# A change to a kernel

A Trainium2 kernel in raw Bass. Each change is traced through the code before it is run; then its result is given, and at the end why.

## The inputs

From the reference program:

~~~python
D_MODEL = 2048
BATCH = 1
SEQ = 1024
DEPTH = 1
DEC_BATCH = 1
DEC_SEQ = 64
PAST_LEN = 128
CHUNK = 64
D_SSM = D_MODEL // 2
D_ATT = D_MODEL // 2
D_INNER = D_SSM + D_ATT
SSM_GROUP = 16
N_GROUPS = D_SSM // SSM_GROUP
STATE_DIM = 64
HEAD_DIM = 128
N_HEADS = D_ATT // HEAD_DIM
Q_BLOCK = 128
D_PROJ = 2 * D_SSM + 4 * D_ATT + N_HEADS
EPS = 1e-6
F_BIAS_INIT = 3.0
DT_MIN = 0.001
DT_MAX = 0.1
kernel_name = "hymba_s5_fox_streaming_encoder"
~~~

The reference program's inputs, by name, type and shape:

~~~text
x_prompt: float32 [1, 1024, 2048]
x_sample: float32 [1, 64, 2048]
cache_k: float32 [1, 1, 128, 8, 128]
cache_v: float32 [1, 1, 128, 8, 128]
cache_logf: float32 [1, 1, 128, 8]
state_ssm_re: float32 [1, 1, 64, 64]
state_ssm_im: float32 [1, 1, 64, 64]
norm_gain: float32 [1, 2048]
w_in: float32 [1, 2048, 6152]
b_f: float32 [1, 8]
q_norm_gain: float32 [1, 128]
k_norm_gain: float32 [1, 128]
ssm_log_dt: float32 [1, 64]
ssm_a_re: float32 [1, 64, 64]
ssm_a_im: float32 [1, 64, 64]
ssm_b_re: float32 [1, 64, 64, 16]
ssm_b_im: float32 [1, 64, 64, 16]
ssm_c_re: float32 [1, 64, 16, 64]
ssm_c_im: float32 [1, 64, 16, 64]
ssm_d: float32 [1, 64, 16]
w_glu: float32 [1, 1024, 1024]
b_glu: float32 [1, 1024]
ssm_out_norm: float32 [1, 1024]
att_out_norm: float32 [1, 1024]
w_out: float32 [1, 2048, 2048]
~~~

## The kernel

This version passes the check below. Parts that the changes do not touch are left out, as marked.

~~~python
import math
from contextlib import ExitStack
import concourse.bass as bass
import concourse.mybir as mybir
D_MODEL, SEQ, DEC, PAST = 2048, 1024, 64, 128
D_SSM = D_ATT = 1024
NH, HD = 8, 128
NG, GC, NP = 64, 16, 64
D_PROJ = 2 * D_SSM + 4 * D_ATT + NH
EPS = 1e-6
P = 128
TOK = SEQ + DEC
KT = D_MODEL // P
TT = SEQ // P + 1
# ... lines 15 to 20 left out
PIECE = 2
# ... lines 22 to 26 left out
CW = 384
COLS = ((0, CW), (CW, CW), (2 * CW, TOK - 2 * CW))
# ... lines 29 to 31 left out
def build_kernel(nc, x_prompt, x_sample, cache_k, cache_v, cache_logf, state_ssm_re, state_ssm_im,
# ... lines 33 to 40 left out
    V, S, G, T = nc.vector, nc.scalar, nc.gpsimd, nc.tensor
# ... lines 42 to 54 left out
    def pool_of(stack):
        def sb(name, shape, dt=f32):
            return stack.enter_context(nc.sbuf_tensor(name, shape, dt))
# ... lines 58 to 65 left out
        def then(self, ins):
            self.eng.wait_ge(self.sem, self.step(ins))
# ... lines 68 to 80 left out
    ys_s = scratch("ys_s", [D_SSM, TOK])
# ... lines 82 to 85 left out
    with ctx:
        sb = pool_of(ctx)
        ident = sb("ident", [P, P])
        identb = sb("identb", [P, P], bf16)
        maskb = sb("maskb", [P, P], bf16)
        ones = sb("ones", [P, P])
# ... lines 92 to 98 left out
        GB = ctx.enter_context(nc.psum_tensor("GB", [P, 3 * 512], f32))
        TB = ctx.enter_context(nc.psum_tensor("TB", [P, 5 * 512], f32))
        def group(bank, b, p=slice(0, P)):
            return bank[p, 512 * b:512 * b + COLS[b][1]]
        def cols(a, b):
            return a[:, COLS[b][0]:COLS[b][0] + COLS[b][1]]
        def halves(bank, a, p=slice(0, P)):
            return ((bank[p, 0:1024].rearrange("p (b c) -> p b c", b=2)[:, :, 0:CW],
                     a[:, 0:2 * CW].rearrange("p (b c) -> p b c", b=2)), (group(bank, 2, p), cols(a, 2)))
        class Weights:
# ... lines 109 to 118 left out
            def split_hi(self, m, s, loads):
                S.wait_ge(self.w_in[s % RAW], 16 * loads)
                S.wait_ge(self.mm, m + 1)
                S.copy(whi[:, s % SPL], wraw[:, s % RAW]).then_inc(self.hi, 1)
# ... lines 123 to 148 left out
        with ExitStack() as st:
# ... lines 150 to 193 left out
            with nc.Block() as block:
                @block.sync
                def _(sp):
# ... lines 197 to 199 left out
                    sp.dma_start(gain[:], norm_gain[0:1, :].to_broadcast([P, D_MODEL])).then_inc(ld_gain, 16)
# ... lines 201 to 212 left out
                    for i, a in enumerate((ssm_c_re, ssm_c_im)):
                        for q in range(4):
                            for g in range(2):
                                src = a[0].rearrange("(q r g) c p -> q g r c p", q=4, g=2)[q, g]
                                sp.dma_start(cin[:, 4 * i + q, g * NP:(g + 1) * NP],
                                             src).then_inc(ld_c, 16)
# ... lines 219 to 225 left out
                    for m in range(1, TT):
                        if m >= 2:
                            sp.wait_ge(x_t, 4 * (m - 1))
                        src = x_prompt[0, m * P:(m + 1) * P] if m < TT - 1 else x_sample[0]
                        sp.dma_start(xt[0:rows[m], m % 2], src).then_inc(ld_x[m % 2], 16)
                    sp.wait_ge(e["t_ev"], 2)
                    sp.dma_start(logf_prompt[0, 0].rearrange("(m p) h -> p m h", p=P), lt[:, 0:TT - 1]).then_inc(e["out"], 16)
                    sp.dma_start(logf_sample[0, 0], lt[0:DEC, TT - 1]).then_inc(e["out"], 16)
# ... lines 234 to 240 left out
                def _(pool):
# ... lines 242 to 252 left out
                    G.tensor_copy(identb[:], ident[:]).then_inc(ident_done, 1)
                @block.scalar
                def _(act):
                    act.wait_ge(ident_done, 2)
                    o = Order(act, "act_order")
                    def x_square(m):
# ... lines 259 to 267 left out
                        S.activation(ssq[0:n, m, 2:3], ssq[0:n, m, 0:1], ACT.Sqrt).then_inc(sqrt_done, 1)
# ... lines 269 to 294 left out
                def _(pe):
# ... lines 296 to 303 left out
                    def tiles(m):
# ... lines 305 to 339 left out
                    ins.then_inc(e["t_mm"], 1)
                @block.vector
                def _(dve):
# ... lines 343 to 382 left out
                    V.tensor_copy(pin[:, 2].rearrange("r (g p) -> r g p", g=2),
                                  ldt[:].unsqueeze(2).to_broadcast([32, 2, NP])).then_inc(dt_bc, 1)
# ... lines 385 to 491 left out
                    dve.wait_ge(e["t_mm"], 1)
                    V.tensor_copy(lt[:, 0:TT - 1], TB[:, 0:64].rearrange("p (m h) -> p m h", h=NH)).then_inc(e["t_ev"], 1)
                    V.tensor_copy(lt[0:DEC, TT - 1], TB[0:DEC, 64:72]).then_inc(e["t_ev"], 1)
                    V.tensor_copy(lfs[:, 0:PAST], TB[0:NH, 512:512 + PAST]).then_inc(e["cum"], 1)
                    V.tensor_copy(lfs[:, PAST:], fx[:, SEQ:TOK]).then_inc(e["cum"], 1)
                    dve.wait_ge(e["one"], 1)
                    V.tensor_tensor_scan(cum[:, 0:SEQ], one8, fx[:, 0:SEQ], 0.0, ALU.mult, ALU.add).then_inc(e["cum"], 1)
                    dve.wait_ge(e["cum"], 3)
                    V.tensor_tensor_scan(cum[:, SEQ:], one8[:, 0:PAST + DEC], lfs, 0.0, ALU.mult, ALU.add).then_inc(e["cum"], 1)
# ... lines 501 to 516 left out
        with ExitStack() as st:
# ... lines 518 to 565 left out
            with nc.Block() as block:
# ... lines 567 to 589 left out
                def _(act):
# ... lines 591 to 596 left out
                    def take_u(tile, ready, count):
                        act.wait_ge(W.done[0], tile + 1)
                        S.copy(cols(UZ, 0), group(GB, 0)).then_inc(e["ga"], 1)
                        act.wait_ge(W.mm, ready)
                        S.copy(cols(UZ, 2), group(GB, 2)).then_inc(e["ga"], count)
                    def body(j, at, last):
                        for s in range(HP if last else 0, NPC):
                            m = number(j, s)
                            if s == at["first"]:
                                act.wait_ge(e["ls_mm"], j + 1)
                                S.copy(LS[:, 0:4], TB[:, 0:512].rearrange("p (a b) -> p a b", a=4)).then_inc(e["ls_act"], 1)
                            if s == HP - 1:
                                take_u(2 * j + 1, W.multiplied(m), 1)
                            if s == NPC - 1:
# ... lines 611 to 613 left out
                                for b in range(3):
# ... lines 615 to 618 left out
                                    S.activation(cols(zs, b), group(GB, b), ACT.Silu).then_inc(e["ga"], 1)
# ... lines 620 to 661 left out
                            if s == at["y"]:
                                act.wait_ge(e["y_mm"], j + 1)
                                S.copy(Y[:, 0:3], TB[:, 3 * 512:3 * 512 + 3 * SC].rearrange("p (g c) -> p g c", g=3))
                                S.copy(Y[:, 6:8], TB[:, 0:2 * SC].rearrange("p (g c) -> p g c", g=2)).then_inc(e["y_act"], 1)
# ... lines 666 to 671 left out
                            if s == at["z"]:
# ... lines 673 to 680 left out
                                act.dma_start(zg_s[ds(j * P, P), :], U[:, 0:TOK]).then_inc(e["zg_out"], 16)
# ... lines 682 to 702 left out
                def _(dve):
# ... lines 704 to 736 left out
                    def take_u(tile):
                        dve.wait_ge(W.done[1], tile + 1)
                        V.tensor_copy(cols(UZ, 1), group(GB, 1)).then_inc(e["gd"], 1)
# ... lines 740 to 837 left out
                def _(pool):
                    o = Order(pool, "pool_ssm")
                    PO = 32
                    def prepare(j):
# ... lines 842 to 851 left out
                        G.tensor_tensor(GR[:, 1], GT[:, 0], GT[:, 1], ALU.add).then_inc(e["g_ready"], 1)
# ... lines 853 to 872 left out
                    def scan(j):
# ... lines 874 to 877 left out
                        G.tensor_tensor(M2[:, 1], SS[:, 1], th, ALU.mult).then_inc(e["m2_done"], 1)
                        pool.wait_ge(e["scan_done"], 2 * j + 1)
                        G.tensor_tensor(M2[:, 0], M1[:, 0], th, ALU.mult).then_inc(e["p2_done"], 1)
                        pool.wait_ge(e["p1_done"], j + 1)
                        h4 = lambda t, i, g: t[g * NP:(g + 1) * NP, i].rearrange("p (q c) -> p q c", q=4)
                        G.tensor_tensor(H[0:NP, 0::2, 1:HC], h4(SS, 0, 0), h4(M2, 1, 0), ALU.add).then_inc(e["h_pool"], 1)
# ... lines 884 to 892 left out
                def _(pe):
                    pe.wait_ge(e["zero_done"], 3)
                    W.credit("pe")
                    def body(j, at, last):
                        for s in range(HP if last else 0, NPC):
# ... lines 898 to 965 left out
                            if s == at["yt"]:
                                pe.wait_ge(e["y_act"], j + 1)
                                pe.wait_ge(e["y_dve"], j + 1)
                                for g in range(8):
                                    T.transpose(TB[:, 512 + g * P:512 + (g + 1) * P], Y[:, g, 0:NB], ident[:])
                                    ins = T.transpose(TB[0:NBS, 3 * 512 + g * P:3 * 512 + (g + 1) * P], Y[:, g, NB + 1:SC], ident[:])
                                ins.then_inc(e["yt_mm"], 1)
                            if s == at["z"]:
                                pe.wait_ge(e["yt_act"], j + 1)
                                pe.wait_ge(e["yt_dve"], j + 1)
                                for t in range(L):
                                    T.transpose(TB[:, 512 + t * P:512 + (t + 1) * P], UC[:, t * P:(t + 1) * P], ident[:])
                                for t in range(L):
                                    ins = T.transpose(TB[:, t * NBS:(t + 1) * NBS], UCS[0:NBS, t * P:(t + 1) * P],
                                                      ident[0:NBS, 0:NBS])
                                ins.then_inc(e["z_mm"], 1)
                                pe.wait_ge(e["fb_ready"], j + 1)
                                T.transpose(TB[0:16, 4 * 512:4 * 512 + P], FB[:], ident[:]).then_inc(e["fin_mm"], 1)
# ... lines 984 to 989 left out
        SQ, SQA = sb("SQ", [P, TOK]), sb("SQA", [P, TOK])
        with ExitStack() as st:
            sbp = pool_of(st)
            QR, KR, VR, ZR = (sbp(n, [P, TOK]) for n in ("QR", "KR", "VR", "ZR"))
            QN, KN = sbp("QN", [P, TOK]), sbp("KN", [P, TOK])
            VT = sbp("VT", [P, TT, P])
            KO = sbp("KO", [P, TT, P])
            NCB = sbp("NCB", [P, CT])
            PR = sbp("PR", [P, SEQ])
            PT = sbp("PT", [P, SEQ])
# ... lines 1000 to 1005 left out
            names = ("ga", "gd", "sq", "ss_mm", "rt", "qn_r", "qn", "kn", "kpt_mm", "kpt", "s_mm", "nmx", "exp", "pn",
                     "pt_mm", "pt_act", "pt_dve", "o_mm", "y", "v_mm", "v_act", "v_dve", "k_mm", "k_act", "k_dve",
                     "in", "zhi", "zlo", "zs_in", "sig", "y1", "yg", "sqg", "sqs", "ys_out", "k_out", "v_out", "y_out", "ysq", "sqa", "init", "qg", "rr")
            e = {n: sem("att_" + n) for n in names}
            KG = D_SSM // P
            GP = KG // PIECE
            ZH, ZL = XH[:, 0:KG], XL[:, 0:KG]
            YH, YL = XH, XL
            SG, QG, ZG, ZS = QR, KR, VR, KO[:].rearrange("p m d -> p (m d)")[:, 0:TOK]
# ... lines 1015 to 1021 stand in the diff
            NCH = D_MODEL // P
            HPC = KG // PIECE
            NPO = 2 * HPC
            GLU0 = NH * NPC
            OUT0 = GLU0 + KG * GP
# ... lines 1027 to 1033 stand in the diff
                return OUT0 + n * NPO + s
            def out_k(s):
                return KG + PIECE * s if s < HPC else PIECE * (s - HPC)
            def raw(slot):
# ... lines 1038 to 1044 left out
            SS_AT = {9: (0, 4), 20: (1, 7)}
            RT_AT = {9: 0, 20: 1}
            REC = 8
            REC_AT = ((11, 12, 13, 14, 15, 16, 17, 18), (22, 22, 23, 23, 25, 25, 26, 26))
# ... lines 1049 to 1057 stand in the diff
                return ROWS[at.index(s)], at.index(s)
            with nc.Block() as block:
                @block.sync
                def _(sp):
                    with sp.Fori(0, NH) as h:
                        for s in range(NPC):
                            col = h * P + 2 * D_SSM + D_ATT * (s // 8)
                            W.load(sp, h * NPC + s, s, col, PIECE * (s % 8))
                    def glu_piece(s):
                        W.load(sp, GLU0 + s, s, s // GP * P, PIECE * (s % GP), w_glu_v)
# ... lines 1068 to 1070 left out
                    def load_ya(k):
                        sp.wait_ge(W.mm, W.multiplied(GLU0 - NPC // 4 + (KG + k) // PIECE))
                        sp.wait_ge(e["y_out"], 16 * (k + 1))
                        sp.dma_start(raw(XL[:, KG + k]), ya_s[k * P:(k + 1) * P, :]).then_inc(yain[k], 16)
                    def load_ys(k):
                        sp.wait_ge(W.mm, W.multiplied(OUT0 - GP + k // PIECE))
                        sp.wait_ge(e["ys_out"], 16 * (k + 1))
                        sp.dma_start(raw(XL[:, k]), ys_s[k * P:(k + 1) * P, :]).then_inc(ysin[k], 16)
# ... lines 1079 to 1084 left out
                    for s in range(RAW, KG * GP):
                        glu_piece(s)
                        if s - RAW < KG - 1:
                            load_ya(s - RAW)
                    for s in range(NPO):
                        out_load(0, s)
                        if s >= HPC:
                            for k in range(PIECE * (s - HPC), min(PIECE * (s - HPC + 1), KG - 1)):
# ... lines 1093 to 1097 left out
                def _(pool):
                    G.memset(SQA[:], 0.0).then_inc(e["init"], 1)
                    pool.wait_ge(e["init"], 1)
                    def part(h, gemm, att, ha):
                        if att:
                            pool.wait_ge(e["y"], NR * (ha + 1))
                            stand(pool, "pool")
                            if gemm:
                                pool.dma_start(ya_s[ds(ha * P, P), :], ZR[:]).then_inc(e["y_out"], 16)
                            pool.wait_ge(e["ysq"], ha + 1)
                            G.tensor_tensor(SQA[:], SQA[:], (SQ if gemm else QG)[:], ALU.add).then_inc(e["sqa"], 1)
                            pool.wait_ge(e["sqa"], ha + 1)
                        if gemm:
# ... lines 1111 to 1114 left out
                            G.tensor_copy(QN[:], QR[:]).then_inc(e["qn"], 1)
# ... lines 1116 to 1119 left out
                            for dst, src in ((CK[:], cache_k[0, 0]), (CV[:], cache_v[0, 0])):
                                pool.dma_start(dst, src.rearrange("t h d -> t (h d)")[:, ds(h * P, P)]).then_inc(e["in"], 16)
                            pool.dma_start(NCB[:], nc_s[ds(h, 1), :].to_broadcast([P, CT])).then_inc(e["in"], 16)
                            for n, src, po, so in (("v", VT, v_prompt, v_sample), ("k", KO, k_prompt, k_sample)):
# ... lines 1124 to 1126 left out
                                pool.dma_start(po[0, 0].rearrange("(m p) h d -> p m (h d)", p=P)[:, :, ds(h * P, P)],
                                               src[:, 0:TT - 1]).then_inc(e[n + "_out"], 16)
                                pool.dma_start(so[0, 0].rearrange("p h d -> p (h d)")[:, ds(h * P, P)],
                                               src[0:DEC, TT - 1]).then_inc(e[n + "_out"], 16)
                    part(0, True, False, None)
                    with pool.Fori(1, NH) as h:
# ... lines 1133 to 1156 stand in the diff
                        if turn is not None:
                            pool.wait_ge(f[f"o_out{b}"], 32 * turn)
                            stand(pool, "pool")
                        pool.dma_start(XO[b][:, 0:TT - 1], x_prompt[0].rearrange("(m p) n -> p m n", p=P)[:, :, ds(n * P, P)]
# ... lines 1161 to 1166 stand in the diff
                    def store(n, b):
                        pool.wait_ge(f["add"], 2 * n + 2)
                        stand(pool, "pool")
                        pool.dma_start(y_prompt[0].rearrange("(m p) n -> p m n", p=P)[:, :, ds(n * P, P)], XO[b][:, 0:TT - 1]
# ... lines 1171 to 1178 stand in the diff
                        for b in range(2):
                            store(2 * i + b, b)
                            residual(2 * i + b + 2, b, i + 1)
                            join(2 * i + b + 1, 1 - b)
# ... lines 1183 to 1188 left out
                def _(act):
# ... lines 1190 to 1194 left out
                    def square_glu(n):
                        act.wait_ge(e["yg"], n + 1)
                        if n:
                            act.wait_ge(e["sqs"], n)
                        if n == KG - 1:
                            act.wait_ge(e["sqa"], NH)
                        S.activation(QG[:], SG[:], ACT.Square).then_inc(e["sqg"], 1)
                    def split_z(k):
                        act.wait_ge(zin[k], 16)
                        S.copy(ZH[:, k], raw(XL[:, k])).then_inc(e["zhi"], 1)
                    def split_ya(k):
                        if k < KG - 1:
                            act.wait_ge(yain[k], 16)
                            S.activation(YH[:, KG + k], raw(XL[:, KG + k]), ACT.Copy, scale=vec[:, 24 + k:25 + k]).then_inc(f["yahi"], 1)
                        else:
                            act.wait_ge(e["y"], NR * NH)
                            S.activation(YH[:, KG + k], ZR[:], ACT.Copy, scale=vec[:, 24 + k:25 + k]).then_inc(f["yahi"], 1)
                    def split_ys(k):
                        if k < KG - 1:
                            act.wait_ge(ysin[k], 16)
                            S.activation(YH[:, k], raw(XL[:, k]), ACT.Copy, scale=vec[:, 16 + k:17 + k]).then_inc(f["yshi"], 1)
                        else:
                            act.wait_ge(e["yg"], KG)
                            act.wait_ge(W.mm, W.multiplied(OUT0 - 1))
                            S.activation(YH[:, k], SG[:], ACT.Copy, scale=vec[:, 16 + k:17 + k]).then_inc(f["yshi"], 1)
                    def part(h, gemm, att, ha):
                        last = isinstance(h, int) and h == NH - 1
                        for s in range(NPC):
# ... lines 1223 to 1230 stand in the diff
                                    act.wait_ge(e["ys_out"], 16 * n)
                                for b in range(3):
                                    if b < 2:
                                        act.wait_ge(W.done[b], 4 * NH + n + 1)
                                    else:
                                        act.wait_ge(W.mm, W.multiplied(NH * NPC + s))
                                    S.activation(cols(SG, b), group(GB, b), ACT.Sigmoid, bias=vec[:, 8 + n:9 + n]
                                                 ).then_inc(e["sig"], 1)
                                table(ACT.Exp)
                            if gemm and s in (7, 15, 23):
# ... lines 1241 to 1244 left out
                                S.copy(cols(raw, 0), group(GB, 0)).then_inc(e["ga"], 1)
                                act.wait_ge(W.mm, W.multiplied(h * NPC + s))
                                S.copy(cols(raw, 2), group(GB, 2)).then_inc(e["ga"], 1)
                            if gemm and s == NPC - 1:
                                if att:
                                    act.wait_ge(e["y_out"], 16 * h)
                                for b in range(3):
# ... lines 1252 to 1255 left out
                                    S.activation(cols(ZR, b), group(GB, b), ACT.Silu).then_inc(e["ga"], 1)
                            if gemm:
# ... lines 1258 to 1262 left out
                            if gemm and s in RT_AT:
                                w = RT_AT[s]
                                table(ACT.Sqrt)
                                act.wait_ge(e["ss_mm"], 2 * h + w + 1)
                                S.activation(SQ[:, 0:SEQ], TB[:, 0:SEQ], ACT.Sqrt, bias=epsc[:], scale=1.0 / HD)
                                S.activation(SQ[:, SEQ:TOK], TB[:, 4 * 512 + P:4 * 512 + P + DEC], ACT.Sqrt, bias=epsc[:],
                                             scale=1.0 / HD).then_inc(e["rt"], 1)
# ... lines 1270 to 1276 left out
                            if att and s == KPT_AT:
                                act.wait_ge(e["kpt_mm"], ha + 1)
                                S.copy(KPT[:], TB[:, 1024:1024 + PAST]).then_inc(e["kpt"], 1)
                            if att and s in T_AT:
                                i, p = row_at(s, T_AT)
                                act.wait_ge(e["pt_mm"], NR * ha + p + 1)
                                if i < NR - 1:
                                    b = min(i + 1, 4) * P
                                    S.copy(PT[:, 0:b], TB[:, 1024:1024 + b]).then_inc(e["pt_act"], 1)
                                else:
                                    S.copy(PT[:, 0:DEC], TB[:, 1024:1024 + DEC])
                                    S.copy(PT[0:DEC, P:P + DEC], TB[0:DEC, 1024 + P:1024 + P + DEC]).then_inc(e["pt_act"], 1)
                            if gemm and s in SQ_AT:
# ... lines 1290 to 1294 left out
                                elif att:
                                    act.wait_ge(e["kn"], h)
                                    act.wait_ge(e["sqa"], ha)
                                S.activation(SQ[:], raw[:], ACT.Square).then_inc(e["sq"], 1)
                            if att and s == YSQ_AT:
                                act.wait_ge(e["y"], NR * (ha + 1))
                                if gemm:
                                    act.wait_ge(e["kn"], h + 1)
                                else:
                                    act.wait_ge(e["sqs"], KG - 1)
                                S.activation((SQ if gemm else QG)[:], ZR[:], ACT.Square).then_inc(e["ysq"], 1)
                            if gemm and s == KT_AT:
                                act.wait_ge(e["k_mm"], h + 1)
# ... lines 1308 to 1313 stand in the diff
                                square_glu(s // GP - 1)
                            if gemm and s == NPC - 2:
                                table(ACT.Silu)
                            if gemm and s == VT_AT:
                                act.wait_ge(e["v_mm"], h + 1)
                                act.wait_ge(e["v_out"], 32 * h)
                                S.copy(VT[:, 0:4], TB[:, 1024:1536].rearrange("p (m d) -> p m d", m=4))
                                S.copy(VT[0:DEC, TT - 1], TB[0:DEC, 4 * 512:4 * 512 + P]).then_inc(e["v_act"], 1)
# ... lines 1322 to 1325 left out
                        part(h, True, True, h - 1)
                    o.leave(NH - 2)
                    part(NH - 1, True, True, NH - 2)
# ... lines 1329 to 1353 stand in the diff
                    with act.Fori(1, NCH - 1) as n:
                        out_chunk(n)
                    out_chunk(NCH - 1)
                @block.vector
                def _(dve):
# ... lines 1359 to 1364 left out
                    def gate_glu(n):
                        dve.wait_ge(e["sig"], 3 * n + 3)
                        dve.wait_ge(e["zs_in"], 32 * (n + 1))
# ... lines 1368 to 1373 stand in the diff
                    def rest_ya(k):
                        dve.wait_ge(f["yahi"], k + 1)
                        V.scalar_tensor_tensor(YL[:, KG + k], raw(XL[:, KG + k]) if k < KG - 1 else ZR[:], vec[:, 24 + k:25 + k],
                                               YH[:, KG + k].bitcast(f32), ALU.mult, ALU.subtract).then_inc(f["yalo"], 1)
                    def rest_ys(k):
                        dve.wait_ge(f["yshi"], k + 1)
                        V.scalar_tensor_tensor(YL[:, k], raw(XL[:, k]) if k < KG - 1 else SG[:], vec[:, 16 + k:17 + k],
                                               YH[:, k].bitcast(f32), ALU.mult, ALU.subtract).then_inc(f["yslo"], 1)
                    def part(h, gemm, att, ha):
                        last = isinstance(h, int) and h == NH - 1
                        for s in range(NPC):
# ... lines 1385 to 1392 stand in the diff
                                if s == 7 and att:
                                    dve.wait_ge(e["qn"], h)
                                V.tensor_copy(cols(raw, 1), group(GB, 1)).then_inc(e["gd"], 1)
                            if gemm:
                                m = s + SPL
# ... lines 1398 to 1405 stand in the diff
                                dve.wait_ge(e["o_mm"], NR * ha + p + 1)
                                V.tensor_tensor(ZR[:, i * P:i * P + n], TB[:, 4 * 512:4 * 512 + n], ZR[:, i * P:i * P + n],
                                                ALU.mult).then_inc(e["y"], 1)
                            if att and s in S_AT:
                                i, p = row_at(s, S_AT)
                                w, n = keys(i)
                                c = 0 if i < NR - 1 else SEQ
# ... lines 1413 to 1420 left out
                                o.then(V.reciprocal(rrec[0:n], rsum[0:n]))
# ... lines 1422 to 1426 left out
                            for w in range(2):
                                for x, at in enumerate(REC_AT[w]):
                                    if gemm and at == s:
                                        if x == 0:
# ... lines 1431 to 1436 stand in the diff
                                V.scalar_tensor_tensor(KN[:], KR[:], vec[:, 33:34], SQ[:], ALU.mult, ALU.mult).then_inc(e["kn"], 1)
                            if gemm and s == KT_AT:
                                dve.wait_ge(e["k_mm"], h + 1)
                                dve.wait_ge(e["k_out"], 32 * h)
                                V.tensor_copy(KO[:, 4:8], TB[:, 512:1024].rearrange("p (m d) -> p m d", m=4)).then_inc(e["k_dve"], 1)
                            if gemm and s == VT_AT:
# ... lines 1443 to 1449 left out
                    o.leave(NH - 2)
                    part(NH - 1, True, True, NH - 2)
                    part(None, False, True, NH - 1)
# ... lines 1453 to 1480 stand in the diff
                            dve.wait_ge(f["bc"], 6)
                        else:
                            dve.wait_ge(f["ot"], n)
                            stand(dve, "dve")
                        for (src, dst), (_, r) in zip(halves(TB, TM), halves(TB, RB[0])):
                            V.tensor_tensor(dst, src, r, ALU.mult).then_inc(f["es"], 1)
                    def add_residual(n, b, turn):
                        dve.wait_ge(f["t_mm"], n + 1)
                        dve.wait_ge(f[f"x_in{b}"], 32 * turn)
                        stand(dve, "dve")
                        V.tensor_tensor(XO[b][0:DEC, TT - 1], XO[b][0:DEC, TT - 1], TB[0:DEC, 2 * 512:2 * 512 + P],
# ... lines 1492 to 1502 stand in the diff
                            if s == HPC - 1:
                                take_att(n, b)
                            if s == NPO - 1:
# ... lines 1506 to 1513 stand in the diff
                    with dve.Fori(0, NCH // 2 - 1) as i:
                        out_chunk(2 * i + 1, 1, i + 1)
                        out_chunk(2 * i + 2, 0, i + 1)
# ... lines 1517 to 1519 left out
                def _(pe):
                    W.credit("pe")
                    def part(h, gemm, att, ha):
                        for s in range(NPC):
                            if gemm:
# ... lines 1525 to 1534 left out
                            else:
                                def free(b):
                                    if s == 0:
                                        pe.wait_ge(e["ga"], 9 * NH - 2 + b)
                                    else:
                                        pe.wait_ge(e["sig"], s // GP * 3 - 2 + b)
                                if s < GP:
                                    pe.wait_ge(e["zlo"], PIECE * (s + 1))
                                W.multiply(GLU0 + s, s, PIECE * (s % GP), s % GP == 0, s % GP == GP - 1, ZH, ZL,
                                           free=free if s % GP == 0 else None)
                            if gemm and s - 1 in RT_AT:
                                pe.wait_ge(e["rt"], 2 * h + RT_AT[s - 1] + 1)
                            if att and s in O_AT:
# ... lines 1548 to 1558 left out
                                else:
                                    T.matmul(O, CV[:], PT[:, 0:DEC], start=True, stop=False)
                                    ins = T.matmul(O, VT[0:DEC, TT - 1], PT[0:DEC, P:P + DEC], start=False, stop=True)
                                ins.then_inc(e["o_mm"], 1)
                            if att and s in S_AT:
# ... lines 1564 to 1580 left out
                                else:
# ... lines 1582 to 1584 left out
                                    T.matmul(TB[0:DEC, PAST:w], q, KN[:, SEQ:TOK], start=True, stop=False)
                                    ins = T.matmul(TB[0:DEC, PAST:w], identb[0:DEC, 0:DEC], maskb[0:DEC, 0:DEC],
                                                   start=False, stop=True)
                                ins.then_inc(e["s_mm"], 1)
                            if att and s == KPT_AT:
                                pe.wait_ge(e["in"], 48 * (ha + 1))
                                pe.wait_ge(e["pt_act"], NR * ha + sum(t < s for t in T_AT))
                                T.transpose(TB[:, 1024:1024 + PAST], CK[:], ident[:]).then_inc(e["kpt_mm"], 1)
                            if att and s in T_AT:
# ... lines 1594 to 1600 left out
                                if i < NR - 1:
                                    for b in range(i + 1):
                                        ins = T.transpose(TB[:, 1024 + b * P:1024 + (b + 1) * P], PR[:, b * P:(b + 1) * P], ident[:])
                                else:
                                    stand(pe, "pe")
                                    T.transpose(TB[:, 1024:1024 + DEC], PR[0:DEC, 0:PAST], ident[0:DEC, 0:DEC])
                                    ins = T.transpose(TB[0:DEC, 1024 + P:1024 + P + DEC], PR[0:DEC, PAST:w], ident[0:DEC, 0:DEC])
                                ins.then_inc(e["pt_mm"], 1)
                            if gemm and s in SS_AT:
# ... lines 1610 to 1614 left out
                                for c, d, n in ((0, 0, 512), (512, 512, 512), (SEQ, 4 * 512 + P, DEC)):
                                    ins = T.matmul(TB[:, d:d + n], ones[:], SQ[:, c:c + n], start=True, stop=True)
                                ins.then_inc(e["ss_mm"], 1)
                            if gemm and s in (KT_AT, VT_AT):
                                src, base, name = (KN, 0, "k") if s == KT_AT else (VR, 1024, "v")
# ... lines 1620 to 1627 left out
                                for m in range(TT):
                                    n = min(P, TOK - m * P)
                                    d = base + m * P if m < TT - 1 else 4 * 512
                                    ins = T.transpose(TB[0:n, d:d + P], src[:, m * P:m * P + n], ident[:])
# ... lines 1632 to 1636 left out
                    def sums(w):
                        if w:
                            pe.wait_ge(e["sqa"], NH)
                            pe.wait_ge(e["y"], NR * NH)
# ... lines 1641 to 1661 stand in the diff
                        if not isinstance(n, int) or n:
                            pe.wait_ge(f["add"], 2 * n)
                        pe.wait_ge(f["es"], 2 * n + 2)
                        stand(pe, "pe")
                        T.transpose(TB[0:DEC, 2 * 512:2 * 512 + P], OT[b][:, SEQ:TOK], ident[:])
                        for m in range(TT - 1):
                            ins = T.transpose(TB[:, 3 * 512 + m * P:3 * 512 + (m + 1) * P], OT[b][:, m * P:(m + 1) * P], ident[:])
                        ins.then_inc(f["t_mm"], 1)
                    def out_chunk(n, b):
                        first = isinstance(n, int) and n == 0
                        for s in range(NPO):
                            free = None
                            if s == 0:
                                def free(i):
                                    if first:
                                        pe.wait_ge(e["sig"], 3 * KG - 2 + i)
                                    else:
                                        pe.wait_ge(f["ea"], 2 * n - (i < 2))
                                        pe.wait_ge(f["bc"], 6)
# ... lines 1681 to 1687 stand in the diff
                                        if i == 2:
                                            pe.wait_ge(f["add"], 2 * n - 1)
                            if first:
                                if s < HPC:
                                    pe.wait_ge(f["yalo"], PIECE * (s + 1))
                                else:
                                    pe.wait_ge(f["yslo"], PIECE * (s - HPC + 1))
                            W.multiply(out_piece(n, s), s, out_k(s), s % HPC == 0, s % HPC == HPC - 1, free=free,
                                       bank=GB if s < HPC else TB)
                            if first and s in SUM_AT:
                                sums(SUM_AT[s])
                            if first and s in BC_AT:
                                broadcast(BC_AT[s])
                            if not first and s == TR_AT:
# ... lines 1702 to 1712 left out
_OUTS = [("y_prompt", (1, SEQ, D_MODEL)), ("y_sample", (1, DEC, D_MODEL)),
         ("k_prompt", (1, 1, SEQ, NH, HD)), ("v_prompt", (1, 1, SEQ, NH, HD)), ("logf_prompt", (1, 1, SEQ, NH)),
         ("hre_prompt", (1, 1, NG, NP)), ("him_prompt", (1, 1, NG, NP)),
         ("k_sample", (1, 1, DEC, NH, HD)), ("v_sample", (1, 1, DEC, NH, HD)), ("logf_sample", (1, 1, DEC, NH)),
# ... lines 1717 to 1733 left out
~~~

## The check

Each version is built for the chip and then run in the instruction-level simulator with its race detector on. The run must end, and the outputs must be finite and agree with the reference within bounds. A version can fail by a data race, a semaphore race, a deadlock, NaN or inf, wrong values, a read of memory that it has not written, or a refusal by the build. The simulator fills memory that was never written with NaN and refuses most reads of bytes that still belong to an earlier tile.

## Change 1, to the kernel above

~~~diff
--- before.py
+++ after.py
@@ -1015,7 +1015,6 @@
             SQS = SQ
             RB = (SQS, SQA)
             rm = sbp("rm", [P, 4, 2, TT])
-            DG = (QN, KN)
             OT = (VR, KR)
             TM = ZR
             XO = (VT, KO)
@@ -1027,7 +1026,7 @@
             zin = [sem(f"att_zin{k}") for k in range(KG)]
             yain = [sem(f"att_yain{k}") for k in range(KG - 1)]
             ysin = [sem(f"att_ysin{k}") for k in range(KG - 1)]
-            onames = ("yahi", "yalo", "yshi", "yslo", "ss", "ms", "rt", "rr", "dg", "bc_mm", "bc", "ea", "es", "ot", "t_mm", "add",
+            onames = ("yahi", "yalo", "yshi", "yslo", "ss", "ms", "rt", "rr", "rs", "bc_mm", "bc", "ea", "sa", "es", "ot", "t_mm", "add",
                       "x_in0", "x_in1", "o_out0", "o_out1")
             f = {n: sem("out_" + n) for n in onames}
             def out_piece(n, s):
@@ -1049,9 +1048,10 @@
             QN_AT, KN_AT, YSQ_AT, KT_AT, VT_AT = 18, 27, 29, 29, 31
             RW = TOK // REC
             Z_AT = {26: (0, 1), 27: (2, 3), 28: (4, 5), 30: (6, 7)}
-            YA_AT = {1: 0, 4: 1, 6: 2, 9: 3, 11: 4, 14: 5, 17: 6, 29: 7}
-            SUM_AT, SCALE_AT, ROOT_AT, BC_AT = {0: 1, 4: 0}, {4: 0}, {4: 0}, {2: 1, 6: 0}
-            TR_AT = 2
+            YA_AT = {1: 0, 9: 1, 14: 2, 17: 3, 20: 4, 22: 5, 25: 6, 29: 7}
+            YS_AT = {0: (0, 1), 2: (2, 3), 3: (4, 5), 4: (6, 7)}
+            SUM_AT, SCALE_AT, BC_AT = {0: 1, 4: 0}, {1: 1, 5: 0}, {5: 1, 7: 0}
+            TR_AT, BC_AT_ATT = 2, 5
             def keys(i):
                 return (P * (i + 1), P) if i < NR - 1 else (PAST + DEC, DEC)
             def row_at(s, at):
@@ -1133,24 +1133,15 @@
                         part(h, True, True, h - 1)
                     def finish_glu(n):
                         pool.wait_ge(e["yg"], n + 1)
-                        if n < KG - 1:
-                            pool.dma_start(ys_s[n * P:(n + 1) * P, :], SG[:]).then_inc(e["ys_out"], 16)
-                        pool.wait_ge(e["sqg"], n + 1)
-                        if n:
-                            G.tensor_tensor(SQS[:], SQS[:], QG[:], ALU.add).then_inc(e["sqs"], 1)
-                        else:
-                            G.tensor_copy(SQS[:], QG[:]).then_inc(e["sqs"], 1)
-                        pool.wait_ge(e["sqs"], n + 1)
+                        pool.dma_start(ys_s[n * P:(n + 1) * P, :], SG[:]).then_inc(e["ys_out"], 16)
                     for n in range(KG):
                         if n == 0:
                             pool.wait_ge(e["v_mm"], NH)
                             pool.wait_ge(e["k_out"], 32 * NH)
                         else:
-                            pool.wait_ge(e["yg"], n)
+                            finish_glu(n - 1)
                         pool.dma_start(ZG[:], zg_s[n * P:(n + 1) * P, :]).then_inc(e["zs_in"], 16)
                         pool.dma_start(ZS, zs_s[n * P:(n + 1) * P, :]).then_inc(e["zs_in"], 16)
-                        if n:
-                            finish_glu(n - 1)
                     part(None, False, True, NH - 1)
                     pool.wait_ge(e["v_out"], 32 * NH)
                     def residual(n, b, turn):
@@ -1161,6 +1152,8 @@
                                        ).then_inc(f[f"x_in{b}"], 16)
                         pool.dma_start(XO[b][0:DEC, TT - 1], x_sample[0][:, ds(n * P, P)]).then_inc(f[f"x_in{b}"], 16)
                     def join(n, b):
+                        if isinstance(n, int) and n == 0:
+                            pool.wait_ge(f["sa"], 1)
                         pool.wait_ge(f["es"], 2 * n + 2)
                         stand(pool, "pool")
                         G.tensor_tensor(OT[b][:], OT[b][:], TM[:], ALU.add).then_inc(f["ot"], 1)
@@ -1171,8 +1164,6 @@
                                        ).then_inc(f[f"o_out{b}"], 16)
                         pool.dma_start(y_sample[0][:, ds(n * P, P)], XO[b][0:DEC, TT - 1]).then_inc(f[f"o_out{b}"], 16)
                     residual(0, 0, None)
-                    finish_glu(KG - 1)
-                    pool.wait_ge(e["k_out"], 32 * NH)
                     residual(1, 1, None)
                     join(0, 0)
                     with pool.Fori(0, NCH // 2 - 1) as i:
@@ -1223,8 +1214,6 @@
                             if last and s in Z_AT:
                                 for k in Z_AT[s]:
                                     split_z(k)
-                            if not gemm and s in YA_AT:
-                                split_ya(YA_AT[s])
                             if not gemm and s % GP == GP - 1:
                                 n = s // GP
                                 if n:
@@ -1308,6 +1297,8 @@
                                 act.wait_ge(e["k_out"], 32 * h)
                                 S.copy(KO[:, 0:4], TB[:, 0:512].rearrange("p (m d) -> p m d", m=4))
                                 S.copy(KO[0:DEC, TT - 1], TB[0:DEC, 4 * 512:4 * 512 + P]).then_inc(e["k_act"], 1)
+                            if not gemm and s in YA_AT:
+                                split_ya(YA_AT[s])
                             if not gemm and s % GP == GP - 2:
                                 table(ACT.Sigmoid)
                             if not gemm and s % GP == 0 and s:
@@ -1329,25 +1320,24 @@
                     part(None, False, True, NH - 1)
                     def root(w):
                         act.wait_ge(f["ms"], 2 - w)
-                        S.activation(rm[:, 1, w, 0:TT - 1], rm[:, 0, w, 0:TT - 1], ACT.Sqrt)
-                        S.activation(rm[0:DEC, 1, w, TT - 1:TT], rm[0:DEC, 0, w, TT - 1:TT], ACT.Sqrt).then_inc(f["rt"], 1)
+                        S.activation(rm[:, 1, w], rm[:, 0, w], ACT.Sqrt).then_inc(f["rt"], 1)
                     def spread(w):
                         act.wait_ge(f["bc_mm"], 2 - w)
                         for b in range(3):
-                            S.copy(cols(RB[w], b), group((GB, TB)[w], b)).then_inc(f["bc"], 1)
-                    for k in range(KG - 1):
-                        split_ys(k)
-                    root(1)
-                    square_glu(KG - 1)
-                    split_ys(KG - 1)
+                            S.copy(cols(RB[w], b), group(GB, b)).then_inc(f["bc"], 1)
                     def out_chunk(n):
                         first = isinstance(n, int) and n == 0
                         for s in range(NPO):
                             m = out_piece(n, s + SPL)
                             if not (isinstance(n, int) and n == NCH - 1 and s + SPL >= NPO):
                                 W.split_hi(m, s + SPL, (OUT0 + s + SPL) // RAW + n * (NPO // RAW) + 1)
-                            if first and s in ROOT_AT:
-                                root(ROOT_AT[s])
+                            if first and s in YS_AT:
+                                for k in YS_AT[s]:
+                                    split_ys(k)
+                            if first and s in SCALE_AT:
+                                root(SCALE_AT[s])
+                                if SCALE_AT[s]:
+                                    square_glu(KG - 1)
                             if first and s in BC_AT:
                                 spread(BC_AT[s])
                     out_chunk(0)
@@ -1368,6 +1358,14 @@
                         V.tensor_tensor(SG[:], SG[:], ZG[:], ALU.mult).then_inc(e["y1"], 1)
                         dve.wait_ge(e["y1"], n + 1)
                         V.tensor_tensor(SG[:], SG[:], ZS, ALU.mult).then_inc(e["yg"], 1)
+                    def add_squares(n):
+                        dve.wait_ge(e["sqg"], n + 1)
+                        if n:
+                            dve.wait_ge(e["sqs"], n)
+                            V.tensor_tensor(SQS[:], SQS[:], QG[:], ALU.add).then_inc(e["sqs"], 1)
+                        else:
+                            dve.wait_ge(e["sqa"], NH - 1)
+                            V.tensor_copy(SQS[:], QG[:]).then_inc(e["sqs"], 1)
                     def rest_z(k):
                         dve.wait_ge(e["zhi"], k + 1)
                         V.tensor_tensor(ZL[:, k], raw(XL[:, k]), ZH[:, k].bitcast(f32), ALU.subtract).then_inc(e["zlo"], 1)
@@ -1385,8 +1383,8 @@
                             if last and s in Z_AT:
                                 for k in Z_AT[s]:
                                     rest_z(k)
-                            if not gemm and s in YA_AT:
-                                rest_ya(YA_AT[s])
+                            if not gemm and s % GP == 0 and s:
+                                gate_glu(s // GP - 1)
                             if gemm and s in (7, 15, 23):
                                 dve.wait_ge(W.done[1], 4 * h + s // 8 + 1)
                                 raw = {7: QR, 15: KR, 23: VR}[s]
@@ -1398,8 +1396,8 @@
                                 W.split_lo(h * NPC + m, m)
                             else:
                                 W.split_lo(NH * NPC + s + SPL, s + SPL)
-                            if not gemm and s % GP == 0 and s:
-                                gate_glu(s // GP - 1)
+                            if not gemm and s % GP == 1 and s > 1:
+                                add_squares(s // GP - 1)
                             if att and s in O_AT:
                                 i, p = row_at(s, O_AT)
                                 n = keys(i)[1]
@@ -1431,6 +1429,8 @@
                                             dve.wait_ge(e["rt"], 2 * h + w + 1)
                                         a = SQ[:, RW * x:RW * (x + 1)]
                                         o.then(V.reciprocal(a, a))
+                            if not gemm and s in YA_AT:
+                                rest_ya(YA_AT[s])
                             if gemm and s == QN_AT:
                                 V.scalar_tensor_tensor(QR[:], QR[:], qg[:], SQ[:], ALU.mult, ALU.mult).then_inc(e["qn_r"], 1)
                             if gemm and s == KN_AT:
@@ -1453,28 +1453,24 @@
                     def scales(w):
                         dve.wait_ge(f["ss"], 2 - w)
                         sums = TB[:, 4 * 512 + TT * w:4 * 512 + TT * (w + 1)]
-                        tiles = ((slice(0, P), slice(0, TT - 1)), (slice(0, DEC), slice(TT - 1, TT)))
-                        ms, rt, rr, tmp = (lambda p, m, i=i: rm[p, i, w, m] for i in range(4))
-                        for p, m in tiles:
-                            ins = V.tensor_scalar(ms(p, m), sums[p, m], 1.0 / D_SSM, EPS, ALU.mult, ALU.add)
-                        ins.then_inc(f["ms"], 1)
+                        ms, rt, rr, tmp = (rm[:, i, w] for i in range(4))
+                        V.tensor_scalar(ms, sums, 1.0 / D_SSM, EPS, ALU.mult, ALU.add).then_inc(f["ms"], 1)
                         dve.wait_ge(f["rt"], 2 - w)
-                        for p, m in tiles:
-                            o.then(V.reciprocal(rr(p, m), rt(p, m)))
-                            o.then(V.tensor_tensor(tmp(p, m), rr(p, m), rr(p, m), ALU.mult))
-                            o.then(V.scalar_tensor_tensor(tmp(p, m), tmp(p, m), -0.5, ms(p, m), ALU.mult, ALU.mult))
-                            o.then(V.scalar_tensor_tensor(rr(p, m), tmp(p, m), 1.5, rr(p, m), ALU.add, ALU.mult))
-                        V.tensor_tensor(DG[w][:, 0:SEQ].rearrange("p (m t) -> p m t", t=P),
-                                        ident[:].unsqueeze(1).to_broadcast([P, TT - 1, P]),
-                                        rm[:, 2, w, 0:TT - 1].unsqueeze(2).to_broadcast([P, TT - 1, P]), ALU.mult)
-                        V.tensor_scalar(DG[w][0:DEC, SEQ:], ident[0:DEC, 0:DEC], rm[0:DEC, 2, w, TT - 1:TT], None, ALU.mult
-                                        ).then_inc(f["dg"], 1)
+                        o.then(V.reciprocal(rr, rt))
+                        o.then(V.tensor_tensor(tmp, rr, rr, ALU.mult))
+                        o.then(V.scalar_tensor_tensor(tmp, tmp, -0.5, ms, ALU.mult, ALU.mult))
+                        V.scalar_tensor_tensor(rr, tmp, 1.5, rr, ALU.add, ALU.mult).then_inc(f["rs"], 1)
                     def take_att(n, b):
                         dve.wait_ge(W.mm, W.multiplied(out_piece(n, HPC - 1)))
-                        if isinstance(n, int) and n == 0:
-                            dve.wait_ge(f["bc"], 3)
                         for (src, dst), (_, r) in zip(halves(GB, OT[b]), halves(GB, RB[1])):
-                            V.tensor_tensor(dst, src, r, ALU.mult).then_inc(f["ea"], 1)
+                            if isinstance(n, int) and n == 0:
+                                V.tensor_copy(dst, src).then_inc(f["ea"], 1)
+                            else:
+                                V.tensor_tensor(dst, src, r, ALU.mult).then_inc(f["ea"], 1)
+                    def scale_att(b):
+                        dve.wait_ge(f["bc"], 3)
+                        dve.wait_ge(f["ea"], 2)
+                        V.tensor_tensor(OT[b][:], OT[b][:], RB[1][:], ALU.mult).then_inc(f["sa"], 1)
                     def take_ssm(n, b):
                         dve.wait_ge(W.mm, W.multiplied(out_piece(n, NPO - 1)))
                         if isinstance(n, int) and n == 0:
@@ -1492,11 +1488,7 @@
                                         ALU.add).then_inc(f["add"], 1)
                         V.tensor_tensor(XO[b][:, 0:TT - 1], XO[b][:, 0:TT - 1],
                                         TB[:, 3 * 512:5 * 512].rearrange("p (m n) -> p m n", n=P), ALU.add).then_inc(f["add"], 1)
-                    for k in range(KG - 1):
-                        rest_ys(k)
                     gate_glu(KG - 1)
-                    scales(1)
-                    rest_ys(KG - 1)
                     def out_chunk(n, b, turn):
                         first = isinstance(n, int) and n == 0
                         for s in range(NPO):
@@ -1506,8 +1498,15 @@
                                 take_ssm(n, b)
                             if not (isinstance(n, int) and n == NCH - 1 and s + SPL >= NPO):
                                 W.split_lo(out_piece(n, s + SPL), s + SPL)
+                            if first and s in YS_AT:
+                                for k in YS_AT[s]:
+                                    rest_ys(k)
                             if first and s in SCALE_AT:
                                 scales(SCALE_AT[s])
+                                if SCALE_AT[s]:
+                                    add_squares(KG - 1)
+                            if first and s == BC_AT_ATT + 1:
+                                scale_att(b)
                             if not first and s == TR_AT:
                                 add_residual(n - 1, 1 - b, turn)
                     out_chunk(0, 0, 0)
@@ -1641,21 +1640,21 @@
                         else:
                             pe.wait_ge(e["sqs"], KG)
                         for m in range(TT):
-                            n = min(P, TOK - m * P)
-                            ins = T.matmul(TB[0:n, 4 * 512 + TT * w + m:4 * 512 + TT * w + m + 1], RB[w][:, m * P:m * P + n],
+                            c = min(m * P, TOK - P)
+                            ins = T.matmul(TB[:, 4 * 512 + TT * w + m:4 * 512 + TT * w + m + 1], RB[w][:, c:c + P],
                                            ones[:, 0:1], start=True, stop=True)
                         ins.then_inc(f["ss"], 1)
                     def broadcast(w):
-                        pe.wait_ge(f["dg"], 2 - w)
+                        pe.wait_ge(f["rs"], 2 - w)
+                        pe.wait_ge(f["ea"], 2)
                         if w == 0:
-                            pe.wait_ge(f["ea"], 2)
-                        bank = (GB, TB)[w]
-                        for b, (c, n) in enumerate(COLS):
-                            full = min(n, SEQ - c)
-                            ins = T.matmul(bank[:, 512 * b:512 * b + full], ones[:], DG[w][:, c:c + full], start=True, stop=True)
-                            if full < n:
-                                ins = T.matmul(bank[:, 512 * b + full:512 * b + n], ones[0:DEC], DG[w][0:DEC, SEQ:],
-                                               start=True, stop=True)
+                            pe.wait_ge(f["bc"], 3)
+                        for m in range(TT):
+                            p = slice(0, P) if m < TT - 1 else slice(P - DEC, P)
+                            n = min(P, TOK - m * P)
+                            c = 512 * (m // 3) + m % 3 * P
+                            ins = T.matmul(GB[:, c:c + n], rm[p, 2, w, m:m + 1].to_broadcast([n, P]), ident[p, p],
+                                           start=True, stop=True)
                         ins.then_inc(f["bc_mm"], 1)
                     def transposes(n, b):
                         pe.wait_ge(f["ot"], n + 1)
@@ -1681,7 +1680,6 @@
                             elif s == HPC:
                                 def free(i):
                                     if first:
-                                        pe.wait_ge(f["bc"], 3)
                                         pe.wait_ge(e["y"], NR * NH)
                                     else:
                                         pe.wait_ge(f["es"], 2 * n - (i < 2))
~~~

### Trace

1. Hunks in order.
- Names: `DG` goes. Semaphore `dg` becomes `rs`, and `sa` is new.
- Schedule tables: `YA_AT` moves later, `YS_AT` is new, `ROOT_AT` goes, `SCALE_AT` and `BC_AT` change, `BC_AT_ATT` = 5.
- Pool: `finish_glu` keeps only `yg` and the SG store, and now runs before the next ZG/ZS load. `finish_glu(KG - 1)` and the `k_out` wait leave the place before `residual(1, 1, None)`. `join(0, 0)` gains a wait on `sa`.
- Scalar: `split_ya` moves within its step, `root` becomes one op over 128 partitions, `spread` always reads GB, and `split_ys`, `root(1)` and `square_glu(7)` move into the first output chunk.
- Vector: `add_squares` takes over the SQS sum, `gate_glu` and `rest_ya` move, `scales` works on all partitions, `take_att` copies first and `scale_att` multiplies later.
- PE: `sums` uses full tiles, `broadcast` uses rm against ident into GB, and one `bc` wait goes.

2. Sums geometry. For m = 0, c = 0; for m = 7, c = 896; for m = 8, `min(m * P, TOK - P)` = min(1024, 960) = 960. Partition p of column 8 is token 960 + p, so sample tokens sit on partitions 64..127. All 128 partitions of the nine columns are written, so `scales` and `root` over full `rm[:, i, w]` read written bytes. Columns are 9..17 for w = 1 and 0..8 for w = 0 in TB bank 4, which are disjoint.

3. Broadcast geometry. At m = 8, p = 64..127 and n = 64. The stationary operand is [64, 128] with the value repeated, the moving one `ident[64:128, 64:128]`, both starting at partition 64. Output j is the value of partition 64 + j, token 1024 + j. Column c = 512*2 + 2*128 = 1280, that is group 2 columns 256..319, matching COLS[2] of width 320. At m = 3, c = 512, token 384, also right. Each matmul stays in a bank. Only later dims are repeated, and partitions come from dim 0.

4. Does `broadcast(1)` overwrite the GEMM result in GB? PE at s = 5 waits `f["ea"]` 2, which the two `take_att` copies give at DVE s = 3. `broadcast(0)` at s = 7 also waits `bc` 3, so Scalar's copies of the first result are finished. Chunk 1 then waits `bc` 6 before it starts in GB. Ordered.

5. `scale_att` at s = 6 waits `bc` 3 and `ea` 2, multiplies VR by SQA and raises `sa`. `join(0, 0)` waits `sa` 1 and `es` 2. SQA's overwrite by `spread(1)` follows `bc_mm`, `rs` and `ss` 1, so PE has finished reading it. The same chain holds for SQS with w = 0.

6. SQS on Vector. `add_squares` runs at s = 5, 9, ..., 29 for n = 0..6. n = 0 waits `sqa` 7, Pool's last read of SQ (head 6). n = 3 waits `sqg` 4 and `sqs` 3. `square_glu(n)` waits `sqs` n before it rewrites QG. At s = 29 Scalar's YSQ waits `sqs` 7, given by Vector at s = 29, which itself needs `sqg` 7 from Scalar at s = 28. No cycle. n = 7 comes at chunk step 1: Scalar's `root(1)`, then `square_glu(7)` on `sqa` 8; Vector's `scales(1)`, then `add_squares(7)`. PE's `sums(0)` at s = 4 waits `sqs` 8. It closes.

7. Can the moved ys splits stall? PE needs `yslo` 2, 4, 6, 8 at s = 4..7. Vector gives 2 at s = 0, 4 at s = 2, 6 at s = 3 and 8 at s = 4. Each step's weight split precedes them. SP's `load_ys` order is unchanged and formerly had to finish before the chunk, so it now has more slack. SP waits for `ys_out` 16*(k+1) up to 112, and Pool stores n = 0..6 give exactly 7*16. Scalar's wait of 16*n before rewriting SG peaks at 112, also met.

8. Removed waits on Pool. The old text before `residual(1, 1, None)` was `finish_glu(KG - 1)`, whose first line is `pool.wait_ge(e["yg"], n + 1)`, a wait for `yg` 8. It is gone. What did it guard? `XO = (VT, KO)`, so `residual(1, 1, None)` DMAs x_prompt into KO[:, 0:8], which is 1024 columns of KO. `ZS` is `KO[:].rearrange(...)[:, 0:TOK]`, the same bytes. `gate_glu(7)` on Vector reads them in `V.tensor_tensor(SG[:], SG[:], ZS, ALU.mult).then_inc(e["yg"], 1)`, the increment that brings `yg` to 8.

9. Is another order left? Pool's last loop trip, n = 7, waits `yg` 7 in `finish_glu(6)` and issues the ZG and ZS loads, raising `zs_in` towards 256, without waiting on it. Then `part(None, False, True, 7)` waits `y` NR*8, `ysq` 8 and `sqa` 8. `ysq` 8 comes from Scalar at s = 29, before the sigmoid of n = 7 at s = 31 that brings `sig` to 24, and `gate_glu(7)` needs `sig` 24. So none of these follows `gate_glu(7)`. Next come `v_out` 256 and `residual(0, 0, None)` into VT. With `turn` None, `residual` skips its only wait. `residual(1, 1, None)` is issued at once; `join`'s waits come after it.

10. The first shared access is even closer: the ZS load of n = 7 and the residual load are both DMA writes to KO on the Pool queue, with no `zs_in` wait between them. The Trainium skill's DMA page says two DMAs on one queue are not ordered in completion; only a semaphore wait orders them. The residual write also overlaps Vector's read of ZS, with no path from `yg` 8 to Pool. The removed `k_out` wait is itself harmless, since n = 0 already waits `k_out` 32*NH.

11. Remaining places. `residual(0, 0, None)` writes VT, which the GLU stage does not alias, guarded by `v_out`. `take_att` writing VR comes after `gate_glu(7)` on Vector, whose own wait for `y1` 8 covers the multiply that reads ZG, the same buffer. ZG reload for n waits `yg` n through `finish_glu(n - 1)`. `stand` is defined in left-out lines, and `residual(1, 1, None)` has no call of it after its skipped branch.

12. Weighing: geometry, PSUM reuse and the semaphore chains hold. The unguarded DMA into KO is present on every schedule as an unordered pair, and it would corrupt the last gating if it lands early. The forecast is that the race detector reports KO before any output is compared.

Verdict before the run: it fails with a data race (chance of passing: 4 in 100).

### Result

The version failed with a data race.

~~~text
RaceCondition: Single-core race (core 0)
WRITE(KO) without proper synchronization with prior op WRITE(KO) that updates att_zs_in_1 to 256, but this WRITE only waited on att_zs_in_1 >= 224 since its last clear or decrement (1 increments before that are not counted). Both are SDMA packets (numbered per (queue, engine) ring, over the whole run, in the order their producers registered them): prior is packets on SWDGE queue 0 (qPoolDynamic) engines 0,1,2,3,4,5,6,7,8,9,10,11,12,13,14,15 (#85 on engine 0); current is packets on SWDGE queue 0 (qPoolDynamic) engines 0,1,2,3,4,5,6,7,8,9,10,11,12,13,14,15 (#88 on engine 0): same ring (engine 0) [cut]
Prior Instruction I-3675 :  PL DMACopy out=[dt.float32@KO_set:[[1152, 128], [1, 1088]]] in=[dt.float32@zs_s_set+974848:[[1088, 128], [1, 1088]]] queue=qPoolDynamic mode=Copy oob_is_err=True cce_op=AluOpType.bypass single_packet=False ant_dge_precooked=False  update:S[att_zs_in_1]+=16
Current Instruction I-3684 :  PL DMACopy out=[dt.float32@KO_set:[[1152, 128], [128, 8], [1, 128]]] in=[dt.float32@in_x_prompt_set+128:[[2048, 128], [262144, 8], [1, 128]]] queue=qPoolDynamic mode=Copy oob_is_err=True cce_op=AluOpType.bypass single_packet=False ant_dge_precooked=False  update:S[out_x_in1_1]+=16
~~~

## Trying a fix

Steps 8 to 10 found it. I-3675 is the last ZS load into KO, bringing `zs_in` to 256; I-3684 is `residual(1, 1, None)` into KO[:, 0:8]. The 224 is seven trips' count. The removed `yg` 8 wait must return there.

~~~diff
--- before.py
+++ after.py
@@ -1165,4 +1165,5 @@
                         pool.dma_start(y_sample[0][:, ds(n * P, P)], XO[b][0:DEC, TT - 1]).then_inc(f[f"o_out{b}"], 16)
                     residual(0, 0, None)
+                    pool.wait_ge(e["yg"], KG)
                     residual(1, 1, None)
                     join(0, 0)
~~~

`gate_glu(7)` waits `zs_in` 256 before its last multiply reads ZS and raises `yg` to 8, so the restored wait orders both the load and the read before the KO write. It needs no later Pool work: all loads and `sqa` 8 are already issued, so no cycle arises. The remaining risk is a second fault hidden in the first output chunk, where broadcasts, `scale_att` and the moved splits are new but trace through cleanly. Chance of passing: 85 in 100.

The patched version passed the check.

The run confirms that the one wait is enough in the simulator; the patched version was not run on a chip. It cures the fault: `yg` 8 covers the load of `ZS` and its reader, where a `zs_in` wait alone would cover only the load. "must return there" is too narrow, since before `residual(0, 0, None)` would also do. It gives up overlap of the second residual load with the last gating. No printed line shows another place to mend.

## Why change 1 failed

The rule is on the Trainium skill's DMA page: two DMAs on one queue or engine are not ordered in completion, and a completion semaphore has to order them. Before the change, the first line of `finish_glu(KG - 1)` waited for the last gating ahead of `residual(1, 1, None)`, and so protected `KO`. By that page a chip is exposed too (not run): the last gating could multiply by `x_prompt` values, or `ZS` bytes that land late could replace part of the residual.

The trace in hindsight. The forecast before the run was right. Steps 8 to 10 decided it and hold. The second hazard of step 10, Vector's read of `ZS` in `gate_glu(7)` against the residual write, is not named by the message; the restored `yg` wait closes it in the patched version as well. The pass of that version also supports, in the simulator, steps 2 to 7 on geometry, bank reuse and semaphore chains. Step 7's order of loads and splits rests partly on left-out `Weights` lines, and step 9's "none of these follows" holds on printed lines only, with the body of `stand` unseen.

To carry over. When a change moves a helper's work to another engine and deletes its last call, list the waits inside that call and check every alias of the buffers they guarded. Two DMA writes to the same bytes are not ordered by sharing one queue; a wait between them that covers the first one's full completion count, directly or through a reader that itself waited for it, orders them.
